# A change to a kernel

A Trainium2 kernel in Tile. Each change is traced through the code before it is run; then its result is given, and at the end why.

## The reference

~~~python
import math
import jax, jax.numpy as jnp
from jax import lax
import numpy as np
D_MODEL = 1024
BATCH = 1
SEQ = 1024
DEPTH = 2
N_A_LAYERS = DEPTH // 2
N_B_LAYERS = DEPTH - N_A_LAYERS
CONV_WIDTH = 31
N_HEADS = 16
N_KV_HEADS = 4
HEAD_DIM = 64
Q_PER_KV = N_HEADS // N_KV_HEADS
WINDOW = 128
BLOCK = 128
ROPE_DIM = HEAD_DIM // 4
ROPE_THETA = 500000.0
D_FF = 4 * D_MODEL
PLE_DIM = 256
DEEPNORM_ALPHA = (2 * DEPTH) ** 0.25
DEEPNORM_BETA = (8 * DEPTH) ** -0.25
LN_EPS = 1e-5
kernel_name = "yoco_conformer_swa_sink_deepnorm"
def layer_norm(x, g, b):
    xf = x.astype(jnp.float32)
    mu = jnp.mean(xf, axis=-1, keepdims=True)
    var = jnp.mean(jnp.square(xf - mu), axis=-1, keepdims=True)
    y = (xf - mu) * lax.rsqrt(var + LN_EPS)
    return (y * g.astype(jnp.float32) + b.astype(jnp.float32)).astype(x.dtype)
def rope_tables(seq_len):
    pos = jnp.arange(seq_len, dtype=jnp.float32)
    inv_freq = ROPE_THETA ** (-jnp.arange(0, ROPE_DIM, 2, dtype=jnp.float32) / ROPE_DIM)
    ang = pos[:, None] * inv_freq[None, :]
    return jnp.cos(ang)[:, None, :], jnp.sin(ang)[:, None, :]
def partial_rope(t, cos, sin):
    half = ROPE_DIM // 2
    x1 = t[..., :half].astype(jnp.float32)
    x2 = t[..., half:ROPE_DIM].astype(jnp.float32)
    rot = jnp.concatenate([x1 * cos - x2 * sin, x2 * cos + x1 * sin], axis=-1).astype(t.dtype)
    return jnp.concatenate([rot, t[..., ROPE_DIM:]], axis=-1)
def conformer_conv(x, w_in, b_in, w_dw, b_dw, ln_g, ln_b, w_out, b_out):
    h = x @ w_in + b_in
    a, gate = jnp.split(h, 2, axis=-1)
    h = a * jax.nn.sigmoid(gate)
    h = lax.conv_general_dilated(
        h, w_dw[:, None, :], window_strides=(1,), padding=[(CONV_WIDTH - 1, 0)],
        dimension_numbers=("NWC", "WIO", "NWC"), feature_group_count=D_MODEL) + b_dw
    h = jax.nn.silu(layer_norm(h, ln_g, ln_b))
    return h @ w_out + b_out
def shared_banded_kv(x, w_k, w_v, cos, sin):
    B, T, _ = x.shape
    nb = T // BLOCK
    k = partial_rope((x @ w_k).reshape(B, T, N_KV_HEADS, HEAD_DIM), cos, sin)
    v = (x @ w_v).reshape(B, T, N_KV_HEADS, HEAD_DIM)
    def band(t):
        tb = t.reshape(B, nb, BLOCK, N_KV_HEADS, HEAD_DIM)
        prev = jnp.pad(tb, ((0, 0), (1, 0), (0, 0), (0, 0), (0, 0)))[:, :-1]
        return jnp.concatenate([prev, tb], axis=2)
    return band(k), band(v)
def band_mask(nb):
    n = jnp.arange(nb)[:, None, None]
    a = jnp.arange(BLOCK)[None, :, None]
    s = jnp.arange(2 * BLOCK)[None, None, :]
    qpos = n * BLOCK + a
    kpos = (n - 1) * BLOCK + s
    rel = qpos - kpos
    return (kpos >= 0) & (rel >= 0) & (rel < WINDOW)
def swa_sink_attention(x, w_q, sinks, w_o, kk, vv, cos, sin):
    B, T, _ = x.shape
    nb = T // BLOCK
    q = partial_rope((x @ w_q).reshape(B, T, N_HEADS, HEAD_DIM), cos, sin)
    q = q.reshape(B, nb, BLOCK, N_KV_HEADS, Q_PER_KV, HEAD_DIM)
    scores = jnp.einsum("bnqkgd,bnskd->bnkgqs", q, kk,
                        preferred_element_type=jnp.float32) * (1.0 / math.sqrt(HEAD_DIM))
    mask = band_mask(nb)[None, :, None, None]
    scores = jnp.where(mask, scores, -jnp.inf)
    sink = sinks.astype(jnp.float32).reshape(1, 1, N_KV_HEADS, Q_PER_KV, 1, 1)
    lse = jnp.logaddexp(jax.nn.logsumexp(scores, axis=-1, keepdims=True), sink)
    probs = jnp.exp(scores - lse).astype(vv.dtype)
    out = jnp.einsum("bnkgqs,bnskd->bnqkgd", probs, vv)
    return out.reshape(B, T, N_HEADS * HEAD_DIM) @ w_o
def sq_relu_mlp(x, w_up, w_down):
    return jnp.square(jax.nn.relu(x @ w_up)) @ w_down
def setup_inputs(seed: int = 0) -> dict:
    key = jax.random.key(seed)
    ks = jax.random.split(key, 32)
    f32 = jnp.float32
    def nrm(k, shape, scale):
        return jax.random.normal(k, shape, f32) * scale
    def gain(k, shape):
        return 1.0 + 0.02 * jax.random.normal(k, shape, f32)
    D = D_MODEL
    HD = N_HEADS * HEAD_DIM
    KVD = N_KV_HEADS * HEAD_DIM
    return {
        "x": nrm(ks[0], (BATCH, SEQ, D), 1.0),
        "p": nrm(ks[1], (DEPTH, BATCH, SEQ, PLE_DIM), 1.0),
        "conv_w_in": nrm(ks[2], (N_A_LAYERS, D, 2 * D), D ** -0.5),
        "conv_b_in": nrm(ks[3], (N_A_LAYERS, 2 * D), 0.02),
        "conv_w_dw": nrm(ks[4], (N_A_LAYERS, CONV_WIDTH, D), CONV_WIDTH ** -0.5),
        "conv_b_dw": nrm(ks[5], (N_A_LAYERS, D), 0.02),
        "conv_ln_g": gain(ks[6], (N_A_LAYERS, D)),
        "conv_ln_b": nrm(ks[7], (N_A_LAYERS, D), 0.02),
        "conv_w_out": nrm(ks[8], (N_A_LAYERS, D, D), D ** -0.5 * DEEPNORM_BETA),
        "conv_b_out": nrm(ks[9], (N_A_LAYERS, D), 0.02),
        "kv_w_k": nrm(ks[10], (D, KVD), D ** -0.5),
        "kv_w_v": nrm(ks[11], (D, KVD), D ** -0.5),
        "attn_w_q": nrm(ks[12], (N_B_LAYERS, D, HD), D ** -0.5),
        "attn_sinks": nrm(ks[13], (N_B_LAYERS, N_HEADS), 0.5),
        "attn_w_o": nrm(ks[14], (N_B_LAYERS, HD, D), HD ** -0.5 * DEEPNORM_BETA),
        "mix_ln_g": gain(ks[15], (DEPTH, D)),
        "mix_ln_b": nrm(ks[16], (DEPTH, D), 0.02),
        "mlp_w_up": nrm(ks[17], (DEPTH, D, D_FF), D ** -0.5),
        "mlp_w_down": nrm(ks[18], (DEPTH, D_FF, D), D_FF ** -0.5 * DEEPNORM_BETA),
        "mlp_ln_g": gain(ks[19], (DEPTH, D)),
        "mlp_ln_b": nrm(ks[20], (DEPTH, D), 0.02),
        "ple_w_proj": nrm(ks[21], (DEPTH, PLE_DIM, D), PLE_DIM ** -0.5),
        "ple_w_gate": nrm(ks[22], (DEPTH, D, D), D ** -0.5),
    }
def reference(x, p, conv_w_in, conv_b_in, conv_w_dw, conv_b_dw, conv_ln_g, conv_ln_b,
              conv_w_out, conv_b_out, kv_w_k, kv_w_v, attn_w_q, attn_sinks, attn_w_o,
              mix_ln_g, mix_ln_b, mlp_w_up, mlp_w_down, mlp_ln_g, mlp_ln_b,
              ple_w_proj, ple_w_gate):
    T = x.shape[1]
    cos, sin = rope_tables(T)
    kk = vv = None
    for i in range(DEPTH):
        if i < N_A_LAYERS:
            y = conformer_conv(x, conv_w_in[i], conv_b_in[i], conv_w_dw[i], conv_b_dw[i],
                               conv_ln_g[i], conv_ln_b[i], conv_w_out[i], conv_b_out[i])
        else:
            if i == N_A_LAYERS:
                kk, vv = shared_banded_kv(x, kv_w_k, kv_w_v, cos, sin)
            j = i - N_A_LAYERS
            y = swa_sink_attention(x, attn_w_q[j], attn_sinks[j], attn_w_o[j], kk, vv, cos, sin)
        x = layer_norm(DEEPNORM_ALPHA * x + y, mix_ln_g[i], mix_ln_b[i])
        x = layer_norm(DEEPNORM_ALPHA * x + sq_relu_mlp(x, mlp_w_up[i], mlp_w_down[i]),
                       mlp_ln_g[i], mlp_ln_b[i])
        x = x + (p[i] @ ple_w_proj[i]) * jax.nn.sigmoid(x @ ple_w_gate[i])
    return x
_drawn_inputs = setup_inputs
def setup_inputs(seed=0):
    import zlib
    import numpy as np
    out = dict(_drawn_inputs(seed))
    spreads = {}
    factors = {'conv_b_in': 8.0,
     'conv_b_dw': 7.799,
     'conv_ln_g': 8.0,
     'conv_ln_b': 8.0,
     'conv_b_out': 4.578,
     'attn_sinks': 8.0}
    for name, (base, spread) in spreads.items():
        noise = np.random.default_rng([zlib.crc32(name.encode()), seed]).standard_normal(out[name].shape)
        drawn = base * np.exp(spread * noise) if base else spread * noise
        out[name] = __import__('jax').numpy.asarray(drawn.astype(out[name].dtype))
    for name, factor in factors.items():
        out[name] = (out[name] * factor).astype(out[name].dtype)
    return out
~~~

## The kernel

This version passes the check below. Parts that the changes do not touch are left out, as marked.

~~~python
import contextlib
import numpy as np
import concourse.bacc as _bacc
import concourse.bass as bass
import concourse.tile as tile
from concourse import mybir
from concourse.bass_utils import run_bass_kernel_spmd as _run
F32 = mybir.dt.float32
F32R = mybir.dt.float32r
AF = mybir.ActivationFunctionType
ALU = mybir.AluOpType
AXIS = mybir.AxisListType.X
P = 128
T = 1024
D = 1024
KB = D // P
NT = T // P
HT = 512
TAPS = 31
NH = 16
HD = 64
ROPE = 16
THETA = 500000.0
ALPHA = 4.0 ** 0.25
EPS = 1e-5
NFF = 4 * D // P
NEG = -1.0e30
WSLOTS = 5
PH = 4
CG = P // PH // 2
NG = 8
SHIFTS = (TAPS + 2 * PH - 2) // PH
EC = SHIFTS * P
HIST = SHIFTS - 1
U = T // PH
LO = 288
LAG = 5
ZC = 288
WAIT = 250.0
GATE_GROUPS = (
# ... lines 41 to 43 left out
PAIRS = ((0, 1), (2, 3), (4, 5), (6, 7))
MIX_GROUPS = (
    (((0, 1, 2, 3), (4, 5, 6, 7)), PAIRS), (PAIRS, PAIRS),
)
SLOTS = dict(raw=2, wh=WSLOTS, wl=WSLOTS, zz=1, A=9, B=8, X=8, E=4, bo=2, g=4, z=4, t=5, v=1, sm=16,
             ps=6, tr=2, sc=0, pv=0)
LATE = 100
EMBED_BY = 150
MARK = (3, 3)
HEAD, TAIL = (4, 2), 2
NC = 8
DOWN = (0,), (1, 2), (3, 4), (5, 6), (7,)
GRAIN = 64
WARM = 7
EARLY = 2
PLAN = (
# ... lines 60 to 69 left out
CST = 256 + NT * 32 + 2 * NH
SLACK = 900.0
# ... lines 72 to 104 left out
    def __init__(self, tag, shape, dtype, space):
        self.tag, self.shape, self.dtype, self.space = tag, shape, dtype, space
        self.tile = None
        self.slot = None
        self.users = 0
        self.end = 0.0
        self.cells = {}
class View:
    def __init__(self, buf, idx, np_, steps=()):
        self.buf, self.idx, self.parts, self.steps = buf, idx, np_, steps
    @property
    def n(self):
        return int(self.idx.size)
    def __getitem__(self, k):
        if not isinstance(k, tuple):
            k = (k,)
        p = self.parts
        if isinstance(k[0], slice):
            p = len(range(*k[0].indices(p)))
        return View(self.buf, self.idx[k[1:]], p, self.steps + (("get", k),))
    def rearrange(self, pat, **kw):
        return View(self.buf, _np_rearrange(self.idx, pat, kw), self.parts, self.steps + (("rea", pat, kw),))
    def bitcast(self, dt):
        return View(self.buf, self.idx, self.parts, self.steps + (("bit", dt),))
    def scatter(self, f, parts, cols, reps):
        i = np.broadcast_to(self.idx[cols], (reps, len(range(*cols.indices(self.idx.shape[0])))))
        return View(self.buf, i, parts, self.steps + (("fn", f),))
    def unsqueeze(self, ax):
        return View(self.buf, np.expand_dims(self.idx, ax - 1), self.parts, self.steps + (("uns", ax),))
    def to_broadcast(self, shape):
        return View(self.buf, np.broadcast_to(self.idx, shape[1:]), self.parts, self.steps + (("bro", shape),))
    def real(self):
# ... lines 137 to 151 left out
    def cells(self):
        if self.buf.space == bass.MemoryType.PSUM:
            return (0,)
        return sorted(set((self.idx.ravel() // GRAIN).tolist()))
# ... lines 156 to 158 left out
    def __init__(self, rec, eng):
        self.rec, self.eng = rec, eng
    def __getattr__(self, name):
        return lambda *a, **k: self.rec.record(self.eng, name, a, k)
TABLE = {"Sigmoid": 1, "Silu": 2, "Exp": 3}
class Recorder:
    def __init__(self):
        self.ops = []
        self.tags = {}
        self.offset = 0
        self.gate = None
        self.slack = 0.0
        self.tensor, self.vector, self.scalar, self.gpsimd, self.sync = (
            Engine(self, e) for e in ("tensor", "vector", "scalar", "gpsimd", "sync")
        )
        self.either = Engine(self, "either")
    def slots(self, tag, names):
        self.tags[tag] = dict(free=[(0.0, n) for n in names], queue=[])
    def _op(self, eng, name, args, kw):
        o = Op()
        o.eng, o.name, o.args, o.kw = eng, name, args, kw
        o.prio = len(self.ops) + self.offset
        o.deps, o.outs, o.bufs, o.left, o.ready, o.end = {}, [], {}, 0, 0.0, 0.0
        o.num = len(self.ops)
        o.slack = self.slack
        o.alloc = None
        self.ops.append(o)
        return o
    def tile(self, tag, shape, dtype=F32, space="SB"):
        b = Buf(tag, list(shape), dtype, space)
        o = self._op("alloc", "alloc", (), {})
        o.alloc = b
        b.maker = o
        return View(b, np.arange(int(np.prod(shape[1:]))).reshape(shape[1:]), shape[0])
    def move(self, src, dst):
        o = self._op("alloc", "move", (src, dst), {})
        o.alloc = Buf(src, None, None, None)
    def record(self, eng, name, args, kw):
        o = self._op(eng, name, args, kw)
        outs = [v for k, v in kw.items() if k in ("out", "accum_out")]
        if "out" not in kw:
            outs.insert(0, args[0])
        allv = [v for v in list(args) + list(kw.values()) if isinstance(v, View)]
        deps = o.deps
        if self.gate is not None:
            deps[self.gate] = True
        for v in allv:
            w = any(v is x for x in outs)
            b = v.buf
            b.last = o
            if b not in o.bufs:
                o.bufs[b] = True
                b.users += 1
                deps[b.maker] = True
            excl = w or b.space == bass.MemoryType.PSUM
            for c in v.cells():
                st = b.cells.get(c)
# ... lines 216 to 222 left out
                else:
                    st[1].append(o)
        o.outv, o.allv = outs, allv
        o.dur = self.cost(o, outs, allv)
        return o
    @contextlib.contextmanager
    def later(self, by):
        self.offset += by
        yield
        self.offset -= by
    @contextlib.contextmanager
    def after(self, what):
        self.gate = what if isinstance(what, Op) else what.buf.last
        yield
        self.gate = None
    def cost(self, o, outs, allv):
        e, n = o.eng, o.name
        f = outs[0].n if outs and isinstance(outs[0], View) else 1024
        if e == "tensor":
            if n == "transpose":
                return 113.5
            return f * 0.4427
        if n == "dma_start":
            return 880.0 if e == "gpsimd" else 380.0
        if e == "scalar":
            t = 60.0 + f * 0.85
            if n == "activation":
                t += sum(c for k, c in (("bias", 90.0), ("scale", 130.0), ("accum_out", 110.0)) if isinstance(o.kw.get(k), View))
            return t
        if e == "gpsimd":
            if n == "tensor_tensor":
                return 460.0 if o.kw["op"] == ALU.pow else 90.0 + 2.2 * f
            return 160.0 + 1.17 * f
        psum = any(v.buf.space == bass.MemoryType.PSUM for v in allv)
        if n == "tensor_scalar" and not psum:
            return 100.0 + f * 0.69
        if n in ("bn_stats", "tensor_reduce"):
            return 69.0 + 1.042 * allv[-1].n
        if n == "reciprocal":
            return 60.0 + 6.3 * f
        t = 120.0 if isinstance(o.kw.get("scalar"), View) else 70.0
        return t + f * 1.042
    def schedule(self):
        import heapq
        for o in self.ops:
            o.deps.pop(o, None)
            o.left = len(o.deps)
            for x in o.deps:
                x.outs.append(o)
        engs = ("tensor", "vector", "scalar", "gpsimd", "sync")
        held = dict(vector=0.0, gpsimd=0.0)
        def both(o):
            if o.eng == "gpsimd":
                return o.name not in ("memset", "dma_start") and o.outv[0].n > 8
            if o.eng != "vector":
                return False
            if o.name == "tensor_copy":
                src = o.allv
            else:
                src = [v for k, v in o.kw.items() if k in ("in0", "in1") and isinstance(v, View)]
            return len(src) > 1 and not any(v.buf.space == bass.MemoryType.PSUM for v in src)
        free = dict.fromkeys(engs, 0.0)
        fut = {e: [] for e in engs}
# ... lines 286 to 289 left out
        lat = 200.0
        same = dict(vector=127.0, scalar=93.0, gpsimd=100.0)
        def delay(o, x):
            a, b = o.eng, x.eng
            if a in ("alloc", "sync") or b == "alloc":
                return 0.0
            if a == b and x.name != "dma_start":
                return same.get(a, 0.0)
            return 200.0 if a == "tensor" else 260.0 if b == "tensor" else 150.0
        def enable(o):
            if o.eng == "alloc":
                return
            for e in ("vector", "gpsimd") if o.eng == "either" else (o.eng,):
                heapq.heappush(fut[e], (o.ready, o.prio, o.num, o))
        def finish(o, end):
            o.end = end
            order.append(o)
            for x in o.outs:
                r = end + delay(o, x) + (0.0 if o.eng in ("tensor", "alloc") else x.slack)
                if r > x.ready:
                    x.ready = r
# ... lines 311 to 313 left out
            for b in o.bufs:
                b.users -= 1
                b.end = max(b.end, end)
                if b.users == 0 and b.slot is not None:
                    heapq.heappush(self.tags[b.tag]["free"], (b.end + lat, b.slot))
                    serve(b.tag)
        def serve(tag):
# ... lines 321 to 392 left out
    def issue(self, tc, make):
        nc = tc.nc
        with tc.manual_schedule():
            for o in self.schedule():
                if o.eng == "alloc":
                    if o.name == "alloc":
                        o.alloc.tile = make(o.alloc)
                    continue
                a = [v.real() if isinstance(v, View) else v for v in o.args]
                k = {n: v.real() if isinstance(v, View) else v for n, v in o.kw.items()}
                getattr(getattr(nc, o.eng), o.name)(*a, **k)
class Stream:
    def __init__(self, em):
        self.em = em
        self.units = []
        self.tiles = []
        self.head = 0
        self.freed = 0
    def add(self, *aps):
        self.units += aps
    def pump(self):
        while len(self.tiles) < min(len(self.units), self.freed + WSLOTS):
            u = self.units[len(self.tiles)]
            self.tiles.append(u() if callable(u) else self.em.prep(u))
    def get(self, n):
        self.pump()
        assert self.head + n <= len(self.tiles), (self.head, n, len(self.tiles))
        r = self.tiles[self.head : self.head + n]
        self.head += n
        return r
    def done(self, n):
        self.freed += n
        self.pump()
class Emit:
    def __init__(self, tc, d):
        self.tc = tc
        self.nc = Recorder()
        self.d = d
        self.hid_tags = ("A", "X")
    def const(self, name, shape, dt):
        self.nc.slots(name, [name])
        return self.nc.tile(name, shape, dt)
    def sb(self, tag, dt=F32, n=HT):
        return self.nc.tile(tag, (P, n), dt)
    def pair(self, tag, dt=F32):
        if tag != "E":
            return self.sb(tag, dt), self.sb(tag, dt)
        w = self.sb("E", dt, 2 * HT)
        return w[:, 0:HT], w[:, HT : 2 * HT]
    def small(self, n):
        return self.nc.tile("sm", (P, n))
    def ps(self, tag="ps"):
        return self.nc.tile(tag, (P, HT), F32, bass.MemoryType.PSUM)
    def prep(self, ap, blocks=None):
        nc = self.nc
        raw = nc.tile("raw", (P, 1024), F32)
        wh = nc.tile("wh", (P, 1024), F32R)
        wl = nc.tile("wl", (P, 1024), F32R)
# ... lines 451 to 461 left out
    def split(self, src, h, l):
        self.nc.scalar.copy(h, src)
        self.nc.vector.tensor_tensor(out=l, in0=src, in1=h.bitcast(F32), op=ALU.subtract)
    def mm3(self, ps, trip, start=True, stop=True, more=False):
        nc = self.nc
        n = len(trip)
        kw = dict(skip_group_check=True) if more else {}
        for i, (lh, ll, rh, rl) in enumerate(trip):
            nc.tensor.matmul(ps, lh, rh, start=start and i == 0, stop=False, **kw)
            nc.tensor.matmul(ps, lh, rl, start=False, stop=False, **kw)
            nc.tensor.matmul(ps, ll, rh, start=False, stop=stop and i == n - 1, **kw)
# ... lines 473 to 488 left out
    def transpose4(self, srcs, slack=0.0):
        ps = self.ps("tr")
        self.nc.slack = slack
        for j, s in enumerate(srcs):
            self.nc.tensor.transpose(ps[:, j * P : (j + 1) * P], s, self.ident)
        self.nc.slack = 0.0
        return ps
    def blocks(self, a):
        return [a[:, j * P : (j + 1) * P] for j in range(4)]
    def to_xT(self, xt, t):
        for q in range(2):
            pv = self.transpose4(self.blocks(xt[q]), SLACK).rearrange("p (a b) -> p a b", a=4)
            sl = (slice(None), slice(4 * q, 4 * q + 4), slice(t * P, (t + 1) * P))
            self.split(pv, self.xTh[sl], self.xTl[sl])
    def phases_to_xT(self, h):
        nc = self.nc
        for kb in range(KB):
            ps = self.ps("tr")
            pv = ps.rearrange("p (u f) -> p f u", f=PH)
            nc.slack = SLACK
            for f in range(PH):
                nc.tensor.transpose(pv[:, f], self.x[h * PH + f][kb // 4][:, kb % 4 * P : (kb % 4 + 1) * P], self.ident)
            nc.slack = 0.0
            sl = (slice(None), kb, slice(h * HT, (h + 1) * HT))
            self.split(ps, self.xTh[sl], self.xTl[sl])
    def load_row(self, tag, ap):
        r = []
        for q in range(2):
            v = self.sb(tag)
            self.nc.sync.dma_start(v, ap[:, q * HT : (q + 1) * HT].to_broadcast([P, HT]))
            r.append(v)
        return r
    def layer_norm(self, t, gb, spill=None):
# ... lines 522 to 530 left out
        if spill:
            for q in range(2):
                nc.sync.dma_start(spill[t][:, q * HT : (q + 1) * HT], xt[q])
    def xs(self, kb, lo, n):
        return self.xTh[:, kb, lo : lo + n], self.xTl[:, kb, lo : lo + n]
    def tok_group(self, tiles, us, last=False):
# ... lines 537 to 549 left out
    def setup(self):
        nc, d = self.nc, self.d
        self.cc = self.const("cst", (P, CST), F32)[:, 0 : 32 + 64 + CG]
        self.ident = self.const("ident", (P, P), F32)
        self.mhalf = self.const("mhalf", (P, 32), F32)[:, 0:1]
        nc.gpsimd.memset(self.mhalf, -0.5)
        self.xTh = self.const("xTh", (P, KB, T), F32R)
        self.xTl = self.const("xTl", (P, KB, T), F32R)
    def warm_up(self):
        nc = self.nc
        z = self.sb("t", F32R)
        nc.vector.memset(z.bitcast(F32), 0.0)
        ps = self.ps()
        for k in range(WARM):
            nc.tensor.matmul(ps, z[:, 0:P], z, start=True, stop=True)
    def load_xT(self, h, kb, queue):
        raw = self.sb("X")
        queue.dma_start(raw, self.d["xT"][kb, :, h * HT : (h + 1) * HT])
        sl = (slice(None), kb, slice(h * HT, (h + 1) * HT))
        self.split(raw, self.xTh[sl], self.xTl[sl])
    def conv(self):
# ... lines 571 to 574 left out
        LOW = slice(P // 2, P)
# ... lines 576 to 583 left out
        Z = {}
        def conv_in(c):
            us = ws.get(2)
            for h in range(2):
                pp = [self.ps() for s in range(2)]
                def part(s, kb):
                    wh, wl = us[kb // 4]
                    o = (kb % 4) * 256 + (1 - s) * P
                    tr = [(wh[:, o : o + P], wl[:, o : o + P], *self.xs(kb, h * HT, HT))]
                    self.mm3(pp[s], tr, kb == 0, kb == KB - 1)
# ... lines 594 to 612 left out
                for j in range(NG):
                    if h == 0 and j % 2 == 0:
                        scr[c, j // 2] = nc.tile(f"scr{c}_{j // 2}", (P, 2 * U), F32, bass.MemoryType.DRAM)
# ... lines 616 to 624 left out
        def taps(c):
            n = PH * SHIFTS
            for jj in range(2):
# ... lines 628 to 630 left out
                V = wc[:, 4 * n : 12 * n].rearrange("p (a o f) -> p a o f", o=2, f=PH)
# ... lines 632 to 637 left out
                V = V.rearrange("p a o f -> p (a o f)")
                pss = [self.ps() for k in range(2)]
                for j in range(2):
                    G = nc.tile("B", (P, 2 * LO), F32R)
# ... lines 642 to 740 left out
        self.mix_out(0, d["w_out"], gb, range(NT))
    def embed(self, i, cols, tag):
        for k in self.embed_tiles(i, cols, tag):
            pass
    def embed_tiles(self, i, cols, tag):
        nc, d, ws = self.nc, self.d, self.ws
        ws.add(d["pT"][i, 0], d["w_proj"][i, cols[0]], d["pT"][i, 1], *[d["w_proj"][i, q] for q in cols[1:]])
# ... lines 748 to 776 left out
    def square(self, src, tag="t"):
        nc = self.nc
        r = self.sb(tag)
        nc.scalar.activation(r, src, AF.Relu)
        sq = r if src.buf.space == bass.MemoryType.PSUM else src
        nc.scalar.activation(sq, r, AF.Square)
        return sq
    def store(self, i, f, what, src):
        o = f % 4 // 2 * HT
        self.nc.sync.dma_start(self.hid[i][f // 4, what][:, o : o + HT], src)
    def keep(self, i, f, c):
# ... lines 788 to 793 left out
        w = nc.tile("zz", (P, 1024), F32)
# ... lines 795 to 807 left out
    def up(self, f, h, u):
        wh, wl = u
        ps = self.ps()
        self.mm3(ps, [
            (wh[:, kb * P : (kb + 1) * P], wl[:, kb * P : (kb + 1) * P], *self.xs(kb, h * HT, HT)) for kb in range(KB)
        ])
        return self.square(ps)
    def pair_units(self, i, f):
        nc, d = self.nc, self.d
        raw, S = {}, {}
        L, R = slice(0, HT), slice(HT, 2 * HT)
        def slot(srcs, parts):
            wh = nc.tile("wh", (P, 1024), F32R)
            wl = nc.tile("wl", (P, 1024), F32R)
            for s, c in zip(srcs, parts):
                nc.scalar.copy(wh[:, c], s)
                nc.vector.tensor_tensor(out=wl[:, c], in0=s, in1=wh[:, c].bitcast(F32), op=ALU.subtract)
            return wh, wl
        def load(k):
            raw[k] = nc.tile("raw", (P, 1024), F32)
            nc.sync.dma_start(raw[k], d["w_up"][i, f + k])
        def u0():
            load(0)
            wh = nc.tile("wh", (P, 1024), F32R)
            wl = nc.tile("wl", (P, 1024), F32R)
            nc.scalar.copy(wh, raw[0])
            nc.vector.tensor_tensor(out=wl, in0=raw[0], in1=wh.bitcast(F32), op=ALU.subtract)
            return wh, wl
        def u1():
            load(1)
            S[1], S[2] = self.sb("g"), self.sb("g")
            nc.vector.tensor_tensor(out=S[1], in0=raw[1][:, L], in1=raw[1][:, R], op=ALU.add)
            nc.vector.tensor_tensor(out=S[2], in0=S[1], in1=raw[0][:, L], op=ALU.subtract)
            return slot((S[2], S[1]), (L, R))
        def u2():
            S[3], S[4] = self.sb("g"), self.sb("g")
            nc.vector.tensor_tensor(out=S[3], in0=raw[0][:, L], in1=raw[1][:, L], op=ALU.subtract)
            nc.vector.tensor_tensor(out=S[4], in0=raw[0][:, R], in1=S[2], op=ALU.subtract)
            return slot((S[3], S[4]), (L, R))
        def u3():
            return slot((raw[1][:, R],), (L,))
# ... lines 849 to 851 left out
        def quarter(k, h):
            return [x[:, k, h * HT : (h + 1) * HT] for x in (self.xTh, self.xTl)]
        def f(x):
            return x.bitcast(F32)
        def tt(a, b, op, out=None):
            o = self.sb("z") if out is None else out
            nc.vector.tensor_tensor(out=o, in0=a, in1=b, op=op)
            return o
        def two(tag):
            return self.pair(tag, F32R)
# ... lines 862 to 884 left out
    def mlp(self, i):
        nc, d, ws = self.nc, self.d, self.ws
        tags, xtags = (dict(zip((2, 1, 3, 4), "XAEB")), "EB") if i == 0 else (dict(zip((2, 1, 3, 4), "XEAB")), "AB")
        first, last = list(range(HEAD[i])), list(range(NFF - TAIL, NFF))
# ... lines 889 to 898 left out
        def alone(f):
            c = {}
            for j in range(2):
                u = ws.get(1)[0]
                for h in range(2):
                    c[j, h] = self.up(f + j, h, u)
                ws.done(1)
            self.keep(i, f, c)
        for f in first[4::2]:
            alone(f)
        T = self.token_forms(tags)
# ... lines 910 to 913 left out
        def prod(u, half, B, ps=None):
            wh, wl = u
            o = half * HT
            more = ps is not None
            ps = ps if more else self.ps()
            self.mm3(ps, [
                (wh[:, o + k * P : o + (k + 1) * P], wl[:, o + k * P : o + (k + 1) * P], *B[k]) for k in range(4)
            ], not more, True, more)
            return ps
        def copy(ps, tag="t"):
            v = self.sb(tag)
            nc.scalar.copy(v, ps)
            return v
        def plus(a, ps):
            nc.vector.tensor_tensor(out=a, in0=a, in1=ps, op=ALU.add)
            return a
# ... lines 930 to 963 left out
    def add_to(self, t, q, ps):
        xt = self.x[t][q]
        if (t, q) in self.scaled:
            self.nc.vector.tensor_tensor(out=xt, in0=xt, in1=ps, op=ALU.add)
        else:
            self.scaled.add((t, q))
            self.nc.vector.scalar_tensor_tensor(out=xt, in0=xt, scalar=ALPHA, in1=ps, op0=ALU.mult, op1=ALU.add)
    def form(self, src, tag=None):
# ... lines 972 to 984 left out
    def part(self, ps, A, B, t, start=True, stop=True, more=False):
        tk = slice(t * P, (t + 1) * P)
        self.mm3(ps, [(a[0][:, tk], a[1][:, tk], *b) for a, b in zip(A, B)], start, stop, more)
    def quarter(self, tag, ap):
        v = self.nc.tile(tag, (P, 1024), F32)
        self.nc.sync.dma_start(v, ap)
        return v
    def down_seven(self, i, cs, start, end):
        nc, d = self.nc, self.d
        sub, add = ALU.subtract, ALU.add
        n = len(cs)
        tags = self.hid_tags
        def A(tag, what):
            return [self.quarter(tag, self.hid[i][c, what]) for c in cs]
        def B(tag, j, q):
            return [self.quarter(tag, d["w_down"][i, c, j, q]) for c in cs]
        def halves(tag, other):
            if start:
                return [list(self.pair(tags[other])) for c in cs]
            return [[self.sb(tag), self.sb(tag)] for c in cs]
        def tt(out, a, b, op):
            for o, x, y in zip(out, a, b):
                if not any(isinstance(v, list) for v in (o, x, y)):
                    nc.vector.tensor_tensor(out=o, in0=x, in1=y, op=op)
                    continue
                o, x, y = (v if isinstance(v, list) else [v[:, 0:HT], v[:, HT : 2 * HT]] for v in (o, x, y))
                for k in range(2):
                    nc.vector.tensor_tensor(out=o[k], in0=x[k], in1=y[k], op=op)
            return out
# ... lines 1014 to 1029 left out
        def residual(h, q, mark=None):
            with nc.after(mark) if mark else contextlib.nullcontext():
                for t in range(4 * h, 4 * h + 4):
                    nc.sync.dma_start(self.x[t][q], self.mid[i][t][:, q * HT : (q + 1) * HT])
# ... lines 1034 to 1066 left out
        else:
            s4 = A("wh", "s4")
        if end:
            gb = self.load_row("g", d["mlp_g"][i : i + 1]), self.load_row("g", d["mlp_b"][i : i + 1])
        product(s4, b22, [(0, 1)], one, last=end)
        if not start:
            s3 = A("wh", "s3")
        two = product(s3, t3, [(1, 1)], None, end)
        a22, b21 = A("raw", (1, 1)), B("wl", 1, 0)
        t4 = tt(b21, b21, t2, sub)
        product(a22, t4, [(1, 0)], two, end, end)
    def ple(self, i):
        nc, d, ws = self.nc, self.d, self.ws
        for cc in range(2):
            ws.add(*[d["w_gate"][i, cc, u] for u in range(4)])
        for cc in range(2):
            us = ws.get(4)
            cs = slice(cc * HT, (cc + 1) * HT)
            for g in GATE_GROUPS[i][cc]:
# ... lines 1086 to 1088 left out
                pss = self.tok_group(g, us)
                for ps, t in zip(pss, g):
                    xt = self.x[t][cc]
                    pr = self.sb("t")
# ... lines 1093 to 1105 left out
    def last_tile(self, us, cs):
# ... lines 1107 to 1110 left out
        for k in range(2):
# ... lines 1112 to 1121 left out
            nc.vector.tensor_tensor(out=xt, in0=xt, in1=s[:, h], op=ALU.add)
            nc.sync.dma_start(self.d["out"][t * P : (t + 1) * P, cs][:, h], xt)
    def dram(self, v, rows, cols, f, parts):
        i = np.concatenate([np.arange(cols.start, cols.stop) + r * T for r in rows])
        return View(v.buf, i, parts, (("fn", f),))
    def part_rows(self, u, h):
        wh, wl = u
        ps = self.ps()
        self.mm3(ps, [
            (wh[:, kb * P : (kb + 1) * P], wl[:, kb * P : (kb + 1) * P], *self.xs(kb, h * HT, HT)) for kb in range(KB)
        ])
        return ps
    def scaled_split(self, src, h, l):
        nc = self.nc
        nc.scalar.mul(h, src, HD ** -0.5)
        nc.vector.scalar_tensor_tensor(
            out=l, in0=src, scalar=HD ** -0.5, in1=h.bitcast(F32), op0=ALU.mult, op1=ALU.subtract
        )
    def keep_rows(self, what, pair, parts, row, first, step, h):
        cols = slice(h * HT, (h + 1) * HT)
        n = parts.stop - parts.start
        for v, t in zip(what, pair):
            dst = self.dram(
                v, (row,), cols, lambda a: a[first : first + (n - 1) * step + 1 : step, cols], n
            )
            self.nc.sync.dma_start(dst, t.bitcast(F32)[parts])
    def keep_query(self, src, row, first, step, h):
        pair = [self.sb("A", F32R) for k in range(2)]
        self.scaled_split(src, *pair)
        self.keep_rows(self.qd, pair, slice(0, P), row, first, step, h)
    def rope_queries(self, x1, x2, h):
        nc = self.nc
        cs, sn = (v[:, h * HT : (h + 1) * HT] for v in self.rt)
        for k, (a, b, op) in enumerate(((x1, x2, ALU.subtract), (x2, x1, ALU.add))):
            m, n = self.sb("t"), self.sb("t")
            nc.vector.tensor_tensor(out=m, in0=a, in1=cs, op=ALU.mult)
            nc.vector.tensor_tensor(out=n, in0=b, in1=sn, op=ALU.mult)
            nc.either.tensor_tensor(out=m, in0=m, in1=n, op=op)
            self.keep_query(m, k, 4 * k, 8, h)
    def keep_keys(self, k, ps, h):
        nc = self.nc
        hi, lo = (self.sb("A", F32R) for j in range(2))
        if k:
            self.split(ps, hi, lo)
            self.keep_rows(self.kd, (hi, lo), slice(0, 64), 3, 2, 4, h)
            self.keep_rows(self.kd, (hi, lo), slice(64, P), 4, 3, 4, h)
            return
        cs, sn = (v[:, h * HT : (h + 1) * HT] for v in self.rt)
        m, n = self.sb("t"), self.sb("t")
        r, a, b = slice(0, 64), slice(0, 32), slice(32, 64)
        nc.vector.tensor_tensor(out=m[r], in0=ps[r], in1=cs[r], op=ALU.mult)
        nc.vector.tensor_tensor(out=n[a], in0=ps[b], in1=sn[a], op=ALU.mult)
        nc.vector.tensor_tensor(out=n[b], in0=ps[a], in1=sn[b], op=ALU.mult)
        nc.vector.tensor_tensor(out=m[a], in0=m[a], in1=n[a], op=ALU.subtract)
        nc.vector.tensor_tensor(out=m[b], in0=m[b], in1=n[b], op=ALU.add)
        self.split(ps[64:P], hi[64:P], lo[64:P])
        self.split(m[r], hi[r], lo[r])
        self.keep_rows(self.kd, (hi, lo), a, 0, 0, 8, h)
        self.keep_rows(self.kd, (hi, lo), b, 1, 4, 8, h)
        self.keep_rows(self.kd, (hi, lo), slice(64, P), 2, 1, 4, h)
    def load_queries(self, n, g):
        q = self.sb("X", F32R)
        tk = slice(n * P, (n + 1) * P)
        rows = (0, 1) + tuple(2 + 3 * (g // 2) + c for c in range(3))
        for k, v in enumerate(self.qd):
            src = self.dram(
                v, rows, tk, lambda a: a.rearrange("(h r) t -> r h t", r=HD)[:, 4 * g : 4 * g + 4, tk], HD
            )
            dst = q.bitcast(F32)[k * HD : (k + 1) * HD].rearrange("p (h t) -> p h t", h=4)
            self.nc.sync.dma_start(dst, src)
        return q
    def load_keys(self, n, g):
        e = self.sb("E", F32R, 768).rearrange("p (k t) -> p k t", k=2)
        lo = max(n - 1, 0) * P
        w = (n + 2) * P - lo
        for k, v in enumerate(self.kd):
            for r in range(2):
                src = self.dram(
                    v, range(5), slice(lo, lo + w),
                    lambda a: a.rearrange("(g r) t -> r g t", r=HD)[:, g, lo : lo + w], HD,
                )
                self.nc.sync.dma_start(e.bitcast(F32)[r * HD : (r + 1) * HD, k, 0:w], src)
        return e
    def load_values(self, n, gp, vf):
        nc = self.nc
        t = self.sb("v", F32R)
        v, d = (t[:, k * 256 : (k + 1) * 256].rearrange("p (g s e) -> p g s e", g=2, s=2) for k in range(2))
        def src(m):
            o = m % 2 * 256 + gp * P
            return vf[m // 2][:, o : o + P].rearrange("p (g e) -> p g e", g=2)
        self.split(src(n), v[:, :, 0, :], v[:, :, 1, :])
        if n:
            w = self.sb("t")[:, 0:P].rearrange("p (g e) -> p g e", g=2)
            nc.either.tensor_tensor(out=w, in0=src(n), in1=src(n - 1), op=ALU.subtract)
            self.split(w, d[:, :, 0, :], d[:, :, 1, :])
        return v, d
    def attention(self):
        nc, d, ws = self.nc, self.d, self.ws
        ac = self.sb("cst", n=CST)
        nc.sync.dma_start(ac[:, 0:256], d["aconst"])
        self.mine, self.mask = ac[:, 0:P], ac[:, P:256]
        self.sink = ac[:, 256 : 256 + NH]
        nc.sync.dma_start(self.sink, d["sinks"].to_broadcast([P, NH]))
        self.rt = [self.sb("E", n=T) for k in range(2)]
        for k in range(2):
# ... lines 1227 to 1238 left out
        def rest(s, c, halves):
            u = ws.get(1)[0]
            for h in halves:
                self.keep_query(self.part_rows(u, h), 2 + 3 * s + c, s * HT + c + 1, 4, h)
            ws.done(1)
# ... lines 1244 to 1247 left out
        def value_rows(t):
            ps = self.ps()[:, 0:256]
            self.mm3(ps, [
                (*self.xs(kb, t * P, P), *[w[:, kb % 4 * 256 : (kb % 4 + 1) * 256] for w in vu[kb // 4]])
                for kb in range(KB)
            ])
            nc.scalar.copy(vf[t // 2][:, t % 2 * 256 : (t % 2 + 1) * 256], ps)
# ... lines 1255 to 1260 left out
        def beside(gp, n):
            for what, *k in PLAN[gp].get(n, ()):
                if what == "query":
                    rest(*k)
                elif what == "value":
                    value_rows(*k)
                    if k[0] == NT - 1:
                        ws.done(2)
                elif what == "load":
                    self.load_residual(range(0, 4))
                elif what == "weight":
                    ws.add(*[d["w_o"][0, u] for u in range(4)])
                    self.ou = ws.get(4)
# ... lines 1274 to 1277 left out
        for gp in range(2):
            before = None
            for n in range(NT):
                tk = slice(n * P, (n + 1) * P)
                if gp:
                    v = self.sb("zz").rearrange("p (k t) -> p k t", k=4)
# ... lines 1284 to 1309 left out
    def load_residual(self, tiles):
        nc = self.nc
        for t in tiles:
            self.x[t] = [self.sb("BA"[t // 4]) for q in range(2)]
            for q in range(2):
                nc.sync.dma_start(self.x[t][q], self.xsp[t // 4][t % 4 * P : (t % 4 + 1) * P, q * HT : (q + 1) * HT])
    def out_tiles(self, cc, g, us, gb=None, last=False):
        nc = self.nc
        for ps, t in zip(self.tok_group(g, us, last=last), g):
            xt = self.x[t][cc]
            nc.vector.scalar_tensor_tensor(out=xt, in0=xt, scalar=ALPHA, in1=ps, op0=ALU.mult, op1=ALU.add)
            if cc:
                self.layer_norm(t, gb, self.mid[1])
    def scores(self, n, g, q, keys):
# ... lines 1324 to 1326 left out
        s = nc.tile("z", (P, 2 * ZC)).rearrange("p (a b) -> p a b", a=4)
        nc.gpsimd.tensor_copy(s[:, :, P], self.sink[:, 4 * g : 4 * g + 4])
        for jj in range(2):
            ps = self.ps("sc").rearrange("p (a b) -> p a b", a=2)
            for j in range(2):
                qs = q[:, (2 * jj + j) * P : (2 * jj + j + 1) * P]
                nc.tensor.matmul(ps[:, j, 0:w], qs, keys[:, 0, ks], start=True, stop=False)
                nc.tensor.matmul(ps[:, j, 0:w], qs, keys[:, 1, ks], start=False, stop=True)
            dst = s[:, 2 * jj : 2 * jj + 2, 0:P]
            if n == 0:
                mask = self.mask.unsqueeze(1).to_broadcast([P, 2, P])
                nc.vector.tensor_tensor(out=dst, in0=ps[:, :, 0:P], in1=mask, op=ALU.add)
                continue
            nc.scalar.copy(dst, ps[:, :, 0:P])
            mine = self.mine.bitcast(mybir.dt.int32).unsqueeze(1).to_broadcast([P, 2, P])
            nc.vector.copy_predicated(dst, mine, ps[:, :, P : 2 * P])
        sm = self.small(16)
        nm, su = (sm[:, 4 * i : 4 * i + 4] for i in range(2))
# ... lines 1345 to 1349 left out
        for h in range(4):
            nc.gpsimd.tensor_scalar(
                out=s[:, h, 0:P], in0=s[:, h, 0:P], scalar1=su[:, h : h + 1], scalar2=0.0, op0=ALU.mult, op1=ALU.add
            )
        return s
    def values(self, s, n, gl, gp, before, vd):
# ... lines 1356 to 1360 left out
        def v(x):
            return x[:, gl].rearrange("p s e -> p (s e)")
        tr = [(v((before or vd)[0]), p) for p in pT]
        if n:
            for p in pT:
                m = self.sb("A", F32R)
                nc.gpsimd.affine_select(
                    out=m, in_=p, pattern=[[0, 4], [1, P]], compare_op=ALU.is_ge, fill=0.0, base=0, channel_multiplier=-1
                )
                tr.append((v(vd[1]), m))
        for i, (l, r) in enumerate(tr):
            nc.tensor.matmul(po, l, r, start=i == 0, stop=i == len(tr) - 1)
        pv = po.rearrange("p (a e t) -> p a e t", a=2, e=2)
        s = self.sb("t")[:, 0:256].rearrange("p (a t) -> p a t", a=2)
        for e in range(2):
            r = slice(e * HD, (e + 1) * HD)
            nc.scalar.copy(s[r], pv[0:HD, :, e, :])
            nc.vector.tensor_tensor(out=s[r], in0=s[r], in1=pv[HD:P, :, e, :], op=ALU.add)
        g = 2 * gp + gl
        tk = slice(n * P, (n + 1) * P)
        if gp:
            sl = (slice(None), slice(2 * g, 2 * g + 2), tk)
            self.split(s, self.xTh[sl], self.xTl[sl])
            return
        nc.sync.dma_start(self.ad.rearrange("p (k t) -> p k t", k=4)[:, 2 * g : 2 * g + 2, tk], s)
    def program(self):
        nc = self.nc
        for tag, n in SLOTS.items():
            nc.slots(tag, [f"{tag}{i}" for i in range(n)])
        for i in range(2):
            for t in range(NT):
                nc.slots(f"proj{i}_{t}", [f"proj{i}_{t}"])
        for h in range(2):
            nc.slots(f"xsp{h}", [f"xsp{h}"])
        for c in range(8):
            for j in range(NG // 2):
                nc.slots(f"scr{c}_{j}", [f"scr{c}_{j}"])
        self.proj = [[nc.tile(f"proj{i}_{t}", (P, D), F32, bass.MemoryType.DRAM) for t in range(NT)] for i in range(2)]
        self.xsp = [nc.tile(f"xsp{h}", (T // 2, D), F32, bass.MemoryType.DRAM) for h in range(2)]
        for i in range(2):
            for t in range(NT):
                nc.slots(f"mid{i}_{t}", [f"mid{i}_{t}"])
            for c in range(NC):
                for k in range(8):
                    nc.slots(f"hid{i}_{c}_{k}", [f"hid{i}_{c}_{k}"])
        for k in ("qdh", "qdl", "kdh", "kdl", "ad"):
            nc.slots(k, [k])
        self.qd = [nc.tile(k, (NH * HD, T), F32, bass.MemoryType.DRAM) for k in ("qdh", "qdl")]
        self.kd = [nc.tile(k, (4 * HD, T), F32, bass.MemoryType.DRAM) for k in ("kdh", "kdl")]
        self.ad = nc.tile("ad", (P, 4 * T), F32, bass.MemoryType.DRAM)
        self.mid = [[nc.tile(f"mid{i}_{t}", (P, D), F32, bass.MemoryType.DRAM) for t in range(NT)] for i in range(2)]
        forms = [(0, 0), (0, 1), (1, 0), (1, 1), "s1", "s2", "s3", "s4"]
        self.hid = [
            {
                (c, v): nc.tile(f"hid{i}_{c}_{k}", (P, 1024), F32, bass.MemoryType.DRAM)
                for c in range(NC) for k, v in enumerate(forms) if v in (forms[:4] if c == 0 else forms[:1] + forms[2:])
            }
            for i in range(2)
        ]
        self.ws = Stream(self)
        self.setup()
        self.conv()
        self.mlp(0)
        self.ple(0)
        self.attention()
        self.mlp(1)
        self.ple(1)
    def run(self):
        tc = self.tc
        self.program()
        with (
            tc.tile_pool(name="sb", bufs=1) as sb,
            tc.tile_pool(name="psum", bufs=1, space=bass.MemoryType.PSUM) as pp,
            tc.tile_pool(name="dram", bufs=1, space=bass.MemoryType.DRAM) as dr,
        ):
            pools = {"SB": sb, "PSUM": pp, "DRAM": dr}
            count = [0]
            def make(b):
                count[0] += 1
                return pools[b.space].tile(b.shape, b.dtype, tag=b.slot, name=f"{b.slot}_{count[0]}")
            self.nc.issue(tc, make)
def layout(a):
    c = np.ascontiguousarray
    def tokmov(w):
        k = w.shape[0] // P
        n = w.shape[1] // HT
        return c(w.reshape(k // 2, 2, P, n, HT).transpose(3, 0, 2, 1, 4).reshape(n, k // 2, P, 1024))
# ... lines 1448 to 1456 left out
    def cm(v):
        return v.reshape(8, P).T
# ... lines 1459 to 1466 left out
    r["cconst"] = c(
        np.concatenate(
            [
                cm(bi[:D]), cm(bi[D:]),
                cm(np.asarray(a["conv_ln_g"])[0]), cm(np.asarray(a["conv_ln_b"])[0]),
                np.tile(bd, (2 * PH, 1)), np.tile(np.eye(CG, dtype=np.float32), (2 * PH, 1)),
# ... lines 1473 to 1479 left out
    ang = np.tile(f, P // len(f))[:, None] * np.arange(T, dtype=np.float32)[None, :]
# ... lines 1481 to 1483 left out
    r["w_out"] = tokmov(np.asarray(a["conv_w_out"])[0])
    def rows(w, heads, dims):
        w = w.reshape(KB, P, -1, HD)[:, :, heads][:, :, :, dims]
        return w.reshape(KB, P, -1).transpose(1, 0, 2)
    wq, wk = np.asarray(a["attn_w_q"])[0], np.asarray(a["kv_w_k"])
# ... lines 1489 to 1509 left out
def kernel(**inputs):
    arrays = layout(inputs)
    nc = _bacc.Bacc("TRN2", target_bir_lowering=False, num_devices=1, dynamic_dma_scratch_size=1024)
    d = {k: nc.dram_tensor("in_" + k + "_dram", v.shape, F32, kind="ExternalInput").ap() for k, v in arrays.items()}
    o = nc.dram_tensor("out_0_dram", (1, T, D), F32, kind="ExternalOutput").ap()
    d["out"] = o.rearrange("b t d -> (b t) d")
    with tile.TileContext(nc) as tc:
        Emit(tc, d).run()
    r = _run(nc, [{"in_" + k + "_dram": v for k, v in arrays.items()}], core_ids=[0])
    return r.results[0]["out_0_dram"]
~~~

## The check

Each version is built for the chip and then run in the instruction-level simulator with its race detector on. The run must end, and the outputs must be finite and agree with the reference within bounds. A version can fail by a data race, a semaphore race, a deadlock, NaN or inf, wrong values, a read of memory that it has not written, or a refusal by the build. The simulator fills memory that was never written with NaN and refuses most reads of bytes that still belong to an earlier tile. Tile gives a tile its slot at its first write; tiles of one tag take their slots in the order in which the code first writes them, while other ready work may be reordered; a deadlock over slots is found when the kernel is built.

## Change 1, to the kernel above

~~~diff
--- before.py
+++ after.py
@@ -243,7 +243,7 @@
                 return 113.5
             return f * 0.4427
         if n == "dma_start":
-            return 880.0 if e == "gpsimd" else 380.0
+            return 880.0 if e == "gpsimd" else 620.0 if any(s[0] == "fn" for v in allv for s in v.steps) else 420.0
         if e == "scalar":
             t = 60.0 + f * 0.85
             if n == "activation":
@@ -1137,18 +1137,28 @@
         nc.vector.scalar_tensor_tensor(
             out=l, in0=src, scalar=HD ** -0.5, in1=h.bitcast(F32), op0=ALU.mult, op1=ALU.subtract
         )
-    def keep_rows(self, what, pair, parts, row, first, step, h):
+    def keep_query_rows(self, pair, row, first, step, h):
+        cols = slice(h * HT, (h + 1) * HT)
+        end = first + (P - 1) * step + 1
+        for k, t in enumerate(pair):
+            dst = self.dram(
+                self.qd, (row + 8 * k,), cols, lambda a: a.rearrange("(x k) t -> x k t", k=2)[first:end:step, k, cols], P
+            )
+            self.nc.sync.dma_start(dst, t.bitcast(F32))
+    def keep_key_rows(self, pair, parts, row, first, step, h):
         cols = slice(h * HT, (h + 1) * HT)
         n = parts.stop - parts.start
-        for v, t in zip(what, pair):
+        end = first + (n - 1) * step + 1
+        for k, t in enumerate(pair):
             dst = self.dram(
-                v, (row,), cols, lambda a: a[first : first + (n - 1) * step + 1 : step, cols], n
+                self.kd, (row + 8 * k,), cols, lambda a: a.rearrange("(x j) (k t) -> x j k t", j=2, k=2)[first:end:step, :, k, cols], n
             )
-            self.nc.sync.dma_start(dst, t.bitcast(F32)[parts])
+            src = t.bitcast(F32)[parts].unsqueeze(1).to_broadcast([n, 2, HT])
+            self.nc.sync.dma_start(dst, src)
     def keep_query(self, src, row, first, step, h):
         pair = [self.sb("A", F32R) for k in range(2)]
         self.scaled_split(src, *pair)
-        self.keep_rows(self.qd, pair, slice(0, P), row, first, step, h)
+        self.keep_query_rows(pair, row, first, step, h)
     def rope_queries(self, x1, x2, h):
         nc = self.nc
         cs, sn = (v[:, h * HT : (h + 1) * HT] for v in self.rt)
@@ -1163,8 +1173,8 @@
         hi, lo = (self.sb("A", F32R) for j in range(2))
         if k:
             self.split(ps, hi, lo)
-            self.keep_rows(self.kd, (hi, lo), slice(0, 64), 3, 2, 4, h)
-            self.keep_rows(self.kd, (hi, lo), slice(64, P), 4, 3, 4, h)
+            self.keep_key_rows((hi, lo), slice(0, 64), 3, 2, 4, h)
+            self.keep_key_rows((hi, lo), slice(64, P), 4, 3, 4, h)
             return
         cs, sn = (v[:, h * HT : (h + 1) * HT] for v in self.rt)
         m, n = self.sb("t"), self.sb("t")
@@ -1176,31 +1186,26 @@
         nc.vector.tensor_tensor(out=m[b], in0=m[b], in1=n[b], op=ALU.add)
         self.split(ps[64:P], hi[64:P], lo[64:P])
         self.split(m[r], hi[r], lo[r])
-        self.keep_rows(self.kd, (hi, lo), a, 0, 0, 8, h)
-        self.keep_rows(self.kd, (hi, lo), b, 1, 4, 8, h)
-        self.keep_rows(self.kd, (hi, lo), slice(64, P), 2, 1, 4, h)
+        self.keep_key_rows((hi, lo), a, 0, 0, 8, h)
+        self.keep_key_rows((hi, lo), b, 1, 4, 8, h)
+        self.keep_key_rows((hi, lo), slice(64, P), 2, 1, 4, h)
     def load_queries(self, n, g):
         q = self.sb("X", F32R)
         tk = slice(n * P, (n + 1) * P)
         rows = (0, 1) + tuple(2 + 3 * (g // 2) + c for c in range(3))
-        for k, v in enumerate(self.qd):
-            src = self.dram(
-                v, rows, tk, lambda a: a.rearrange("(h r) t -> r h t", r=HD)[:, 4 * g : 4 * g + 4, tk], HD
-            )
-            dst = q.bitcast(F32)[k * HD : (k + 1) * HD].rearrange("p (h t) -> p h t", h=4)
-            self.nc.sync.dma_start(dst, src)
+        rows += tuple(r + 8 for r in rows)
+        src = self.dram(self.qd, rows, tk, lambda a: a.rearrange("(h r) t -> r h t", r=P)[:, 4 * g : 4 * g + 4, tk], P)
+        self.nc.sync.dma_start(q.bitcast(F32).rearrange("p (h t) -> p h t", h=4), src)
         return q
     def load_keys(self, n, g):
         e = self.sb("E", F32R, 768).rearrange("p (k t) -> p k t", k=2)
         lo = max(n - 1, 0) * P
-        w = (n + 2) * P - lo
-        for k, v in enumerate(self.kd):
-            for r in range(2):
-                src = self.dram(
-                    v, range(5), slice(lo, lo + w),
-                    lambda a: a.rearrange("(g r) t -> r g t", r=HD)[:, g, lo : lo + w], HD,
-                )
-                self.nc.sync.dma_start(e.bitcast(F32)[r * HD : (r + 1) * HD, k, 0:w], src)
+        hi = (n + 2) * P
+        src = self.dram(
+            self.kd, (*range(5), *range(8, 13)), slice(lo, hi),
+            lambda a: a.rearrange("(g r) (k t) -> r g k t", r=P, k=2)[:, g, :, lo:hi], P,
+        )
+        self.nc.sync.dma_start(e.bitcast(F32)[:, :, 0 : hi - lo], src)
         return e
     def load_values(self, n, gp, vf):
         nc = self.nc
@@ -1403,10 +1408,10 @@
             for c in range(NC):
                 for k in range(8):
                     nc.slots(f"hid{i}_{c}_{k}", [f"hid{i}_{c}_{k}"])
-        for k in ("qdh", "qdl", "kdh", "kdl", "ad"):
+        for k in ("qd", "kd", "ad"):
             nc.slots(k, [k])
-        self.qd = [nc.tile(k, (NH * HD, T), F32, bass.MemoryType.DRAM) for k in ("qdh", "qdl")]
-        self.kd = [nc.tile(k, (4 * HD, T), F32, bass.MemoryType.DRAM) for k in ("kdh", "kdl")]
+        self.qd = nc.tile("qd", (NH * P, T), F32, bass.MemoryType.DRAM)
+        self.kd = nc.tile("kd", (4 * P, 2 * T), F32, bass.MemoryType.DRAM)
         self.ad = nc.tile("ad", (P, 4 * T), F32, bass.MemoryType.DRAM)
         self.mid = [[nc.tile(f"mid{i}_{t}", (P, D), F32, bass.MemoryType.DRAM) for t in range(NT)] for i in range(2)]
         forms = [(0, 0), (0, 1), (1, 0), (1, 1), "s1", "s2", "s3", "s4"]
~~~

### Trace

1. The hunks in order.
 - `cost`: a sync `dma_start` is modelled at 620.0 ns if any view has an "fn" step, else 420.0 (was 380.0). It touches only the recorder's schedule.
 - `keep_rows` is split in two. `keep_query_rows` writes `self.qd` under bookkeeping row `row + 8 * k`. `keep_key_rows` writes `self.kd` with a broadcast source, same row rule. Both slice inside a lambda.
 - `keep_query` calls the first and `keep_keys` calls the second, six calls in all. Tag "A" tiles are unchanged.
 - `load_queries` becomes one DMA into all 128 partitions of an "X" tile.
 - `load_keys` becomes one DMA into an "E" tile of 768 columns viewed as [128, 2, 384].
 - `program`: slots `qd` and `kd` replace four names. Shapes are (2048, 1024) and (512, 2048) in DRAM.

2. Cost hunk. `any(s[0] == "fn" for v in allv for s in v.steps)` runs over `allv`, which holds only `View` objects, each with a `steps` tuple. Every step shown starts with a string. No element fails. The order of ready operations may move, but recorded dependencies still bind it.

3. Intended query layout. `"(x k) t -> x k t", k=2` on 2048 rows gives x in 0..1023 and physical row 2x+k.
 - Rope rows: `first` = 4*k of `rope_queries`, step 8, so x = 0, 8, ..., 1016 or 4, ..., 1020. `end` = first + 127*8 + 1 = 1017 or 1021, inside 1024.
 - Other rows: first = s*512 + c + 1, step 4, last x = 512 + 3 + 508 = 1023 for s=1, c=2. `end` is 1024.
 - The load `"(h r) t -> r h t", r=P` puts head h, dimension d, part k at partition 2d+k. With x = 64h+d, row 2x+k = 128h+2d+k, so the intended maps agree.

4. Intended key layout. `"(x j) (k t) -> x j k t"` puts x = 64g+d at rows 2x+j and columns k*1024+t. The load with r=P reads row 128g+2d+j, so both copies of key dimension d fall on partitions 2d and 2d+1. These match the interleaved query partitions. `scores` multiplies `qs` by `keys[:, 0, ks]` and then `keys[:, 1, ks]`. A contraction over partitions does not care about a common permutation, so the intended sum holds.

5. Shapes. The key source is `t.bitcast(F32)[parts].unsqueeze(1).to_broadcast([n, 2, HT])`. The recorder's idx goes (512) to (1, 512) to (2, 512), and the destination slice is [n, 2, 512]. A DMA source may repeat elements, by the Trainium skill's page on DMA, and the two destination rows differ in j, so no destination element is named twice inside one DMA. For the key load, n=0 gives lo=0, hi=256, width 256; n=2 gives 128..512, width 384; n=6 gives 640..1024, width 384. The call site is in the left-out lines of `attention`; the old range had the same ends.

6. Recorder cells. Query rows are 0..7 for k=0 and 8..15 for k=1. Loads take (0, 1, 2..4) or (0, 1, 5..7) plus the same +8. Keys write 0..4 and 8..12, and the load lists `(*range(5), *range(8, 13))`. Row r occupies indices from r*1024, so rows do not alias in cells of 64. Each load follows every keep whose bookkeeping row and columns it names.

7. When is the slice lambda evaluated? `dram` returns `View(v.buf, i, parts, (("fn", f),))` and stores f without calling it. `Buf.tile` is `None` until `issue` runs `o.alloc.tile = make(o.alloc)`, and `issue` calls `v.real()` only then. `run` calls `self.program()` in full before `self.nc.issue(tc, make)`. The body of `real` is partly left out, but f needs a real tile as its argument, and none exists during recording. Every lambda therefore runs after the loop that made it has ended.

8. What do the new lambdas capture? In `keep_query_rows` the loop is `for k, t in enumerate(pair)` and the lambda ends in `[first:end:step, k, cols]`. Here `k` is the loop variable of the enclosing function, not a default argument, so it is read when the lambda runs.
 - Trip k=0: bookkeeping row `row + 0`, computed at once; source `t` = high part, bound at once; lambda stored.
 - Trip k=1: bookkeeping row `row + 8`; source = low part; lambda stored.
 - At issue both lambdas of one call share one cell, whose value is 1. Both DMAs write rows 2x+1.
 The old lambda used only `first`, `n`, `step` and `cols`, none of which changed in its loop.

9. Consequence in `qd`. In the rope call with k=0, h=0 (first=0), both DMAs target rows 1, 17, 33, ... of columns 0:512. No DMA targets rows 0, 16, 32, ... Over all calls every odd row receives its high part and its low part, one over the other, and every even row remains unwritten. No other printed line writes `self.qd`.

10. Consequence in `kd`. The lambda `[first:end:step, :, k, cols]` has the same capture. Both DMAs land in columns 1024+t, so columns 0..1023 of all 512 rows stay unwritten. The two overlapping writes have different recorder cells, yet they overlap in the real DRAM tile, whose access history orders write after write. A race is not what these lines establish.

11. The first reads. `load_queries(0, 0)` reads `a.rearrange("(h r) t -> r h t", r=P)[:, 0:4, 0:128]`: partition 0 is row 0 for head 0, which is unwritten. Every even partition is. `load_keys(0, 0)` reads `[:, 0, :, 0:256]`, whose k=0 plane is entirely unwritten. The DRAM tiles are fresh, with one slot per name and no earlier tenant, so a refusal for stale ownership does not arise. Memory never written holds NaN in the simulator.

12. Propagation. If nothing catches it at the loads, the query tile has NaN on 64 partitions and `keys[:, 0, ks]` is all NaN. Unless the NaN is caught at its operands, `nc.tensor.matmul(ps[:, j, 0:w], qs, keys[:, 0, ks], start=True, stop=False)` then gives NaN for every score. The mask is added or copied over, neither of which removes a NaN in the causal part.

13. Remaining places. `load_queries` and `load_keys` lambdas capture `g`, `tk`, `lo` and `hi`, all fixed per call. DRAM size is 8 MiB for `qd` and 4 MiB for `kd`, and SBUF tags do not change. The old names `qdh` and `kdh` have no printed use left.

14. Weighing. The layout itself is consistent, but the loop variable inside the deferred lambda is certain on every schedule. Half of each buffer is never stored, and the loads fetch it. The forecast is NaN entering through the first query or key load and being caught there or in the scores. The nearest other label is the read of unwritten memory itself; since the unwritten bytes of these DRAM tiles are filled with NaN rather than refused as unwritten, the NaN is the expected symptom.

Verdict before the run: it produces NaN or inf (chance of passing: 3 in 100).

### Result

The version produced NaN or inf.

~~~text
NonfiniteError: kd_256_320 has 32768 nan elements, 50%
~~~

## Trying a fix

Step 8 found this fault: the stored lambdas read `k` after the loop, as 1. `kd_256_320` names the `kd` tile; its 50% NaN is step 10's unwritten column half, and 32768 is half of 512 rows by 128 columns. Binding `k` per trip in both helpers mends `kd` and `qd`.

~~~diff
--- before.py
+++ after.py
@@ -1143,5 +1143,5 @@
         for k, t in enumerate(pair):
             dst = self.dram(
-                self.qd, (row + 8 * k,), cols, lambda a: a.rearrange("(x k) t -> x k t", k=2)[first:end:step, k, cols], P
+                self.qd, (row + 8 * k,), cols, lambda a, k=k: a.rearrange("(x k) t -> x k t", k=2)[first:end:step, k, cols], P
             )
             self.nc.sync.dma_start(dst, t.bitcast(F32))
@@ -1152,5 +1152,5 @@
         for k, t in enumerate(pair):
             dst = self.dram(
-                self.kd, (row + 8 * k,), cols, lambda a: a.rearrange("(x j) (k t) -> x j k t", j=2, k=2)[first:end:step, :, k, cols], n
+                self.kd, (row + 8 * k,), cols, lambda a, k=k: a.rearrange("(x j) (k t) -> x j k t", j=2, k=2)[first:end:step, :, k, cols], n
             )
             src = t.bitcast(F32)[parts].unsqueeze(1).to_broadcast([n, 2, HT])
~~~

Each stored lambda now carries its own `k`, so high and low parts land in disjoint rows of `qd` and column halves of `kd`, matching the loads. No tile or space total changes. The remaining risk is a second fault that the NaN hid: the four-dimensional key load, the broadcast source, or an order or slot problem from the new costs. The layout arithmetic agrees, so a pass is likely. Chance of passing: 82 in 100.

The patched version passed the check.

The pass confirms that binding `k` cures the fault, with no added order and nothing given up. It proves neither hunk alone, and the patched version was not run on a chip. The try's "512 rows by 128 columns" matches no printed load of `kd`: `load_keys` at n=0 reads 128 × 2 × 256 elements, half of them 32768. Its "four-dimensional key load" has three dimensions once `g` is indexed.

## Why change 1 failed

The deciding rule comes from the language of the code: a lambda reads an enclosing loop variable when it is called, while `row + 8 * k` and the source are evaluated at once. The old code gave each part its own tensor `v`, bound at once.

A chip would be harmed too, by the code: stale DRAM bytes where high parts belong, and high and low parts overwriting each other. Not run.

The trace in hindsight. Steps 7 and 8 decided it and hold: evaluation comes after the loops, and `k` is captured. The result settles that the NaN is reported on `kd` data rather than in the scores, which step 14 left open, and that no race was reported before it. The message shows nothing of `qd`; its unwritten half rests on step 9, and the patched version binds `k` there too. Step 7 leaned on the partly left-out `real`, and step 12 on left-out lines of `scores`. The layout algebra of steps 3 to 5 is borne out by the pass of the patched version.

To carry over. When a change makes a stored lambda use a loop variable, and the lambda is called after its trip of the loop has ended, check whether the value is bound at creation. Compare it with arguments in the same call that are evaluated at once.
